# A change to a kernel

A Trainium2 kernel in raw Bass. Each change is traced through the code before it is run; then its result is given, and at the end why.

## The inputs

From the reference program:

~~~python
D_MODEL = 1024
BATCH = 1
SEQ = 512
DEPTH = 4
N_MIXERS = 3
N_A = (DEPTH + 2) // 3
N_B = (DEPTH + 1) // 3
N_C = DEPTH // 3
D_RNN = 1280
A_HEADS = 16
A_HEAD_DIM = D_RNN // A_HEADS
A_CONV = 4
LRU_C = 8.0
D_SGU = D_MODEL
SGU_CHUNK = 128
SGU_GROUPS = 8
SGU_GROUP_DIM = D_SGU // SGU_GROUPS
D_CONV = D_MODEL
C_CONV = 3
D_FF = 4 * D_MODEL
EPS = 1e-6
DEPTH_2 = 1
HEAD_DIM = 64
RWKV_HEADS = 16
RWKV_DIM = RWKV_HEADS * HEAD_DIM
DECAY_LORA = 64
AAA_LORA = 64
GATE_LORA = 160
GN_EPS = HEAD_DIM * 1e-5
RWKV_IN = 3 * RWKV_DIM + DECAY_LORA + AAA_LORA + GATE_LORA
DIL_GROUPS = ((128, 1), (512, 4), (2048, 16))
HEADS_PER_GROUP = 4
ATTN_HEADS = 3 * HEADS_PER_GROUP
ATTN_DIM = ATTN_HEADS * HEAD_DIM
ATTN_OUT_DIM = HEADS_PER_GROUP * HEAD_DIM
IN_SPLITS = (RWKV_DIM, RWKV_DIM, RWKV_DIM, DECAY_LORA, AAA_LORA, GATE_LORA,
             ATTN_DIM, ATTN_DIM, ATTN_DIM, D_MODEL, D_MODEL)
N_IN = RWKV_IN + 3 * ATTN_DIM + 2 * D_MODEL
MEM_LEN = 256
XATTN_HEADS = 4
def setup_inputs(seed=0):
    out = dict(first_inputs(seed))
    for name, value in second_inputs(seed + 1).items():
        if name != "x":
            out[name + "_2"] = value
    return out
def setup_inputs(seed=0):
    import zlib
    import numpy as np
    out = dict(_drawn_inputs(seed))
    spreads = {}
    factors = {'a_gate_a_b': 3.317,
     'norm_mix_g_2': 4.253,
     'a0_2': 4.094,
     'gn_w_2': 8.0,
     'gn_b_2': 8.0,
     'norm_x_g_2': 8.0,
     'norm_mem_g_2': 8.0,
     'norm_ffn_g_2': 11.236,
     'norm_final_g_2': 7.452}
    for name, (base, spread) in spreads.items():
        noise = np.random.default_rng([zlib.crc32(name.encode()), seed]).standard_normal(out[name].shape)
        drawn = base * np.exp(spread * noise) if base else spread * noise
        out[name] = __import__('jax').numpy.asarray(drawn.astype(out[name].dtype))
    for name, factor in factors.items():
        out[name] = (out[name] * factor).astype(out[name].dtype)
    return out
~~~

## The kernel

This version passes the check below. Parts that the changes do not touch are left out, as marked.

~~~python
import math
from contextlib import ExitStack
import concourse.bass as bass
from concourse import mybir
ALU = mybir.AluOpType
ACT = mybir.ActivationFunctionType
AX = mybir.AxisListType
F32 = mybir.dt.float32
F32R = mybir.dt.float32r
P = 128
T = 512
D = 1024
ND = D // P
# ... lines 14 to 20 left out
CH = 64
NC = T // CH
# ... lines 23 to 28 left out
    def __init__(self, name, w, groups, upg, kb, col, row0=0, rhs="x", kind="plain", period=None, swap=False,
                 n=T, only1=False, hook=False):
        self.name, self.w, self.groups, self.upg, self.kb, self.col, self.row0 = name, w, groups, upg, kb, col, row0
        self.rhs, self.kind, self.period, self.swap, self.n, self.only1, self.hook = rhs, kind, period, swap, n, only1, hook
class At:
    def __init__(self, st, i, c, half):
        self.j, self.st, self.c, self.i, self.half_i = i + c, st, c, i, half
    def unit(self, s):
        return self.i * self.st.upg + (self.st.u0 + self.c * self.st.upg + s)
    def slot(self, s):
# ... lines 39 to 60 left out
def build(nc, a, out):
# ... lines 62 to 80 left out
    xh = pers("xh", [P, ND, T], F32R)
    xl = pers("xl", [P, ND, T], F32R)
    ident = pers("ident", [P, P])
    ones = pers("ones", [P, P])
    headones = pers("headones", [P, P])
    rs = pers("rs", [P, T])
    acc = pers("acc", [P, T])
    tmp = pers("tmp", [P, 2, T + 8])
    hf = pers("hf", [P, 2, T])
    sq = hf
# ... lines 91 to 141 left out
    AR = at("AR", 0, [P, NC, NH2, 2, CH])
    BT = at("BT", 32, [P, NC, NH2, CH])
    KT = at("KT", 48, [P, NC, NH2, CH])
    VT = at("VT", 64, [P, NH2, T])
# ... lines 146 to 148 left out
    PCt = at("PC", 94, [P, NC, NH2])
# ... lines 150 to 182 left out
    ps = [ctx.enter_context(nc.psum_tensor(f"ps{i}", [P, T], F32)) for i in range(8)]
    x_spill = nc.dram_tensor("x_spill", [P, ND, T], F32).ap()
    gate_spill = nc.dram_tensor("gate_spill", [16, P, T], F32).ap()
    bonus_spill = nc.dram_tensor("bonus_spill", [ND, P, T], F32).ap()
# ... lines 187 to 191 left out
    evac = sem("tiles_evacuated")
    acted = sem("tiles_acted")
    pooled = sem("pool_done")
    squared = sem("squares_ready")
# ... lines 196 to 200 left out
    def s(name):
        if name not in S:
            S[name] = sem(name)
        return S[name]
    stages = {}
# ... lines 206 to 208 left out
        st = Stage(name, *args, **kw)
        st.u0, st.g0, st.a0, st.q0, st.t0, st.n0 = (count[k] for k in "ugaqtn")
        st.norm = (count["q"], count["n"] - 1)
        back = {"x": ND, "h": 16, "y": 5 * st.upg if st.upg == 2 else ND + 2 * (name == "merge"), "m": None}[st.rhs]
        st.need0 = count["t"] - back if (st.hook or st.rhs in "hy") and back else None
        st.s0 = 8 * count["n"]
        st.nosplit = name in ("l3_mlp_down1", "ffn_down1")
        st.loop = st.kind in ("relu", "resid", "fin", "gelu", "sigm", "scale", "gelusq")
# ... lines 217 to 227 left out
        stages[name] = st
# ... lines 229 to 231 left out
        stages[name] = (count["t"], count["a"])
# ... lines 233 to 236 left out
        stages[name] = (count["q"], count["n"], count["a"], count["t"])
# ... lines 238 to 242 left out
    G_MIX, G_MLP, G_FIN, G_B, G_MIX2, G_X, G_MEM, G_FFN, G_FIN2 = 0, 32, 64, 72, 80, 88, 96, 104, 112
# ... lines 244 to 250 left out
        kind, j = l % 3, l // 3
# ... lines 252 to 293 left out
    def weights(st, j, su):
        if st.kind == "merge":
            return (a["p_rwkv_2"][0], 0, 8, j // 2 * 256) if j % 2 == 0 else (a["p_attn_2"][0], 0, 2, j // 2 * 256)
        return st.w, st.row0 + su * st.kb, st.kb, st.col(j)
    srcs = {"x": (xh, xl), "h": (hh, hl), "y": (yh, yl), "m": (mh, ml)}
    def sp_stage(sp, st):
        def body(p, first):
            for su in range(st.upg):
# ... lines 302 to 304 left out
                sp.dma_start(raw[:, p.slot(su), 0:kb], src).then_inc(landed[p.slot(su)], 16)
        run_groups(sp, st, body)
    def act_split(act, p, su):
        act.wait_ge(landed[p.slot(su)], p.turn(su) * 16 + 16)
        act.wait_ge(units, p.unit(su) + 1)
        nc.scalar.activation(wh[:, p.slot(su)], raw[:, p.slot(su)], ACT.Copy).then_inc(upper, 1)
    def dve_split(dve, p, su):
        dve.wait_ge(upper, p.unit(su) + 1)
        nc.vector.tensor_tensor(wl[:, p.slot(su)], raw[:, p.slot(su)], wh[:, p.slot(su)],
# ... lines 314 to 319 left out
    def pe_stage(pe, st):
        ops = srcs[st.rhs]
        need = (lambda k: st.need0 + k + 1) if st.need0 is not None else None
        def body(p, first):
            banks = [ps[2 * p.pair()], ps[2 * p.pair() + 1]]
            pe.wait_ge(evac, p.group() * 2 + 2)
            for su in range(st.upg):
                slot = p.slot(su)
                kb = st.kb if st.kind != "merge" else (8, 2)[p.c % 2]
                pe.wait_ge(lower, p.unit(su) + 3)
                k0 = su * kb
                terms = ((wh, 0), (wh, 1), (wl, 0))
# ... lines 332 to 345 stand in the diff
                mts = (1,) if st.kind == "lora" and p.c == 1 else (0, 1)
                for k in range(kb):
                    kk = k0 + k
                    if st.kind == "merge" and p.c % 2:
                        kk = ND + k
                    if need and (p.c < 1 or st.kind == "merge"):
# ... lines 352 to 357 stand in the diff
                                                    ops[oi][:, kk, 0:st.n],
                                                    start=k == 0 and su == 0 and n_ == 0,
                                                    stop=k == kb - 1 and su == st.upg - 1 and n_ == 2)
                last.then_inc(units, 1)
            if first:
# ... lines 363 to 370 stand in the diff
        pe.wait_ge(pooled, n[0])
        nc.tensor.matmul(ps[4][:], ones[:], acc[:], start=True, stop=True).then_inc(ssum, 1)
    def act_norm(act, n):
        act.wait_ge(ssum, n[1] + 1)
        nc.scalar.activation(sd[:, 0], ps[4][:], ACT.Sqrt, scale=1.0 / D, bias=small[:, 0:1]).then_inc(rooted, 1)
    def dve_norm(dve, n):
        dve.wait_ge(rooted, n[1] + 1)
        link(nc.vector.reciprocal(rs[:], sd[:, 0]))
    links = [0]
    def link(ins):
        links[0] += 1
        ins.then_inc(chain, 1)
        nc.vector.wait_ge(chain, links[0])
    def col(k, c):
# ... lines 385 to 390 stand in the diff
        def body(p, first):
            split_next(act_split, act, p, st)
            if first:
                act_norm(act, st.norm)
            if custom:
                custom(p)
            for mt in range(2):
                t = p.j * 2 + mt
                if custom or st.kind in ("scale", "resid", "conv4", "tok", "memk", "memv"):
                    continue
                act.wait_ge(evac, p.group() * 2 + 5 + mt)
                if st.kind in ("fin", "gelusq"):
                    act.wait_ge(pooled, p.i * 2 + (st.q0 + 2 * p.c + mt))
                act.wait_ge(evac, 1)
                if st.kind == "relu":
                    nc.scalar.activation(hh[:, bass.ds(t, 1)], tmp[:, mt:mt + 1, 0:T], ACT.Square).then_inc(acted, 1)
                elif st.kind == "fin":
                    if not st.nosplit:
                        nc.scalar.activation(xh[:, bass.ds(t, 1)], x[:, bass.ds(t, 1)], ACT.Copy,
                                             scale=gaincol(st, t)).then_inc(acted, 1)
                    nc.scalar.activation(sq[:, mt:mt + 1], x[:, bass.ds(t, 1)], ACT.Square).then_inc(squared, 1)
                elif st.kind == "gelusq":
                    nc.scalar.activation(dest[:, bass.ds(t, 1)], tmp[:, mt:mt + 1, 0:T], fn).then_inc(acted, 1)
                    act.wait_ge(acted, p.i * 2 + (st.a0 + 2 * p.c + mt + 3))
                    nc.scalar.activation(sq[:, mt:mt + 1], dest[:, bass.ds(t, 1)], ACT.Square).then_inc(squared, 1)
                elif st.kind in ("gelu", "sigm"):
                    nc.scalar.activation(dest[:, bass.ds(t, 1)], tmp[:, mt:mt + 1, 0:T], fn).then_inc(acted, 1)
        run_groups(act, st, body)
    def pool_stage(pool, st):
        if st.kind not in ("relu", "fin", "gelusq"):
            return
        if st.kind in ("fin", "gelusq"):
            pool_norm_start(pool, st.n0)
        def body(p, first):
            for mt in range(2):
                if st.kind == "relu":
                    pool.wait_ge(evac, p.group() * 2 + 5 + mt)
                    nc.gpsimd.tensor_tensor(hf[:, mt], tmp[:, mt, 0:T], tmp[:, mt, 0:T], ALU.mult).then_inc(pooled, 1)
                else:
                    pool.wait_ge(squared, p.i * 2 + (st.s0 + 2 * p.c + mt + 1))
                    pool.wait_ge(pooled, p.i * 2 + (st.q0 + 2 * p.c + mt + 1))
                    nc.gpsimd.tensor_tensor(acc[:], acc[:], sq[:, mt], ALU.add).then_inc(pooled, 1)
# ... lines 433 to 437 left out
    def dve_stage(dve, st, dest=None, custom=None, early=None):
        def body(p, first):
            split_next(dve_split, dve, p, st)
            if first:
                dve_norm(dve, st.norm)
# ... lines 443 to 446 left out
            t0 = p.j * 2
            if custom:
                custom(p, b)
            elif st.kind == "relu":
                for mt in range(2):
                    nc.vector.scalar_tensor_tensor(out=tmp[:, mt, 0:T], in0=ps[b + mt][:], scalar=0.0, in1=rs[:],
                                                   op0=ALU.max, op1=ALU.mult).then_inc(evac, 1)
                for mt in range(2):
                    dve.wait_ge(acted, p.i * 2 + (st.a0 + 2 * p.c + mt + 3))
                    dve.wait_ge(pooled, p.i * 2 + (st.q0 + 2 * p.c + mt + 1))
                    t = t0 + mt
                    nc.vector.tensor_tensor(hl[:, bass.ds(t, 1)], hf[:, mt:mt + 1], hh[:, bass.ds(t, 1)],
                                            ALU.subtract).then_inc(split, 1)
            elif st.kind in ("resid", "fin"):
                for mt in range(2):
                    xt = x[:, bass.ds(t0 + mt, 1)]
                    nc.vector.tensor_tensor(xt, xt, ps[b + mt][:].rearrange("p (a n) -> p a n", a=1),
                                            ALU.add).then_inc(evac, 1)
                if st.kind == "fin" and not st.nosplit:
                    for mt in range(2):
                        t = t0 + mt
                        dve.wait_ge(acted, p.i * 2 + (st.a0 + 2 * p.c + mt + 3))
                        nc.vector.scalar_tensor_tensor(out=xl[:, bass.ds(t, 1)], in0=x[:, bass.ds(t, 1)],
                                                       scalar=gaincol(st, t), in1=xh[:, bass.ds(t, 1)],
                                                       op0=ALU.mult, op1=ALU.subtract).then_inc(split, 1)
            elif st.kind in ("gelu", "sigm", "gelusq", "spill"):
# ... lines 473 to 482 stand in the diff
                                            ps[b + mt][:].rearrange("p (a n) -> p a n", a=1),
                                            rs[:].rearrange("p (a n) -> p a n", a=1), ALU.mult).then_inc(evac, 1)
# ... lines 485 to 495 left out
    GAB, GXB, LAM, CCONV, W0C, A0C, KKC, KAC = 0, 20, 40, 60, 84, 92, 100, 108
# ... lines 497 to 512 left out
    def pool_init(pool):
        pool.sem_inc(lower, 2)
        pool.sem_inc(units, 2)
        pool.sem_inc(evac, 4)
        pool.sem_inc(acted, 2)
        made = s("constants_made")
        nc.gpsimd.memset(ident[:], 0.0).then_inc(made, 1)
        nc.gpsimd.memset(ones[:], 1.0).then_inc(made, 1)
# ... lines 521 to 531 left out
        pool_squares(pool, stages["init"])
    def pool_squares(pool, norm):
        q0, n = norm[0], norm[1]
        pool_norm_start(pool, n)
        for t in range(ND):
            pool.wait_ge(squared, 8 * n + t + 1)
            pool.wait_ge(pooled, q0 + t + 1)
            nc.gpsimd.tensor_tensor(acc[:], acc[:], sq[:, t % 2], ALU.add).then_inc(pooled, 1)
    def pe_init(pe):
# ... lines 541 to 547 left out
        for t in range(ND):
            if t >= 3:
                pe.wait_ge(s("x_set"), t - 2)
# ... lines 551 to 568 stand in the diff
            nc.vector.tensor_copy(prm[i][:, 0:n_rows[i]], ps[7][:, i * P:i * P + n_rows[i]]).then_inc(s("prm_ready"), 1)
        dve.wait_ge(s("prm_ready"), 4)
        nc.vector.tensor_scalar(omu[:, 0:27], prm[3][:, MU:MU + 27], -1.0, 1.0, ALU.mult, ALU.add)
        for t in range(ND):
# ... lines 573 to 583 stand in the diff
        lam = prm[2][:, LAM:LAM + 20]
        lab, e, z, z2, q = (small[:, 4:24], small[:, 24:44], small[:, 44:64], c8[:, 0], c8[:, 1])
# ... lines 586 to 590 left out
        link(nc.vector.reciprocal(z, z))
# ... lines 592 to 599 left out
        link(nc.vector.scalar_tensor_tensor(out=q, in0=q, scalar=2.0, in1=z, op0=ALU.mult, op1=ALU.add))
# ... lines 601 to 613 left out
    def act_upper(act, name, t, f, src=None, to=None):
        act.wait_ge(s(name + "_y"), src if src is not None else t + 1)
        nc.scalar.activation((yh if to is None else to)[:, t], f, ACT.Copy).then_inc(acted, 1)
    def dve_lower_y(dve, name, t, f):
        dve.wait_ge(acted, stages[name][1] + t + 3)
# ... lines 619 to 633 left out
    def dve_conv4(l):
        n, j = f"l{l}", l // 3
        def custom(p, b):
# ... lines 637 to 639 left out
            for mt in range(2):
                t = 2 * p.j + mt
                w = lambda k: col(1, CONVW + (j * 4 + k) * NR + t)
                nc.vector.tensor_tensor(xpad[:, mt, 3:3 + T], ps[b + mt][:], rs[:], ALU.mult).then_inc(evac, 1)
                nc.vector.wait_ge(evac, p.group() * 2 + 5 + mt)
# ... lines 645 to 666 left out
    def act_a(act, l):
        n, j = f"l{l}", l // 3
        for t0 in range(0, NR, 2):
            for t in (t0, t0 + 1):
                act.wait_ge(s("a_band"), done(l) + t + 1)
                b = 4 + 2 * (t % 2)
                nc.scalar.activation(ra[:, t], ps[b][:], ACT.Sigmoid, bias=col(2, GAB + j * NR + t)).then_inc(s("a_gates"), 1)
                nc.scalar.activation(ig[:, t], ps[b + 1][:], ACT.Sigmoid, bias=col(2, GXB + j * NR + t)).then_inc(s("a_gates"), 1)
            if t0 == 0:
                act.wait_ge(s("c8_ready"), 1)
            for t in (t0, t0 + 1):
# ... lines 678 to 680 left out
                nc.scalar.activation(ra[:, t], ra[:, t], ACT.Exp, scale=c8[:, 0, k:k + 1]).then_inc(s("a_exp"), 1)
        for t in range(NR):
            act.wait_ge(s("a_var"), done(l) + t + 1)
            nc.scalar.activation(th[:, t], th[:, t], ACT.Sqrt).then_inc(s("a_root"), 1)
# ... lines 685 to 695 left out
    def act_gate(l):
        n = f"l{l}"
        def custom(p):
            for mt in range(2):
                t = 2 * p.j + mt
                nc.scalar.wait_ge(evac, p.group() * 2 + 5 + mt)
                nc.scalar.activation(ga[:, t], tmp[:, mt, 0:T], ACT.Gelu_apprx_tanh).then_inc(s("a_gelu"), 1)
# ... lines 703 to 709 left out
    def dve_gate(l):
# ... lines 711 to 719 left out
        def custom(p, b):
            j = p.j
            for mt in range(2):
                if j:
                    nc.vector.wait_ge(s("a_gelu"), done(l) + 2 * j - 1 + mt)
                nc.vector.tensor_tensor(tmp[:, mt, 0:T], ps[b + mt][:], rs[:], ALU.mult).then_inc(evac, 1)
# ... lines 726 to 777 left out
    def dve_b(dve, norm):
# ... lines 779 to 783 left out
        dve.wait_ge(acted, stages["l1_u"].a0 + 10)
# ... lines 785 to 794 left out
    def dve_conv3(p, b):
        which, t0 = p.j % 3, p.j // 3 * 2
# ... lines 797 to 799 left out
        for mt in range(2):
            t = t0 + mt
            w = lambda k: col(2, CCONV + k * 8 + t)
            if which == 0:
                nc.vector.tensor_tensor(gcs[:, mt], ps[b + mt][:], rs[:], ALU.mult).then_inc(evac, 1)
            elif which == 1:
                nc.vector.tensor_tensor(tmp[:, mt, 0:T], ps[b + mt][:], rs[:], ALU.mult).then_inc(evac, 1)
                nc.vector.wait_ge(evac, p.group() * 2 + 5 + mt)
                link(nc.vector.tensor_tensor(pc[:, mt, 2:2 + T], tmp[:, mt, 0:T], gcs[:, mt], ALU.mult))
# ... lines 809 to 812 left out
            else:
                nc.vector.tensor_tensor(tmp[:, mt, 0:T], ps[b + mt][:], rs[:], ALU.mult).then_inc(evac, 1)
                nc.vector.wait_ge(evac, p.group() * 2 + 5 + mt)
                nc.vector.tensor_tensor(cv[:, mt], cv[:, mt], tmp[:, mt, 0:T], ALU.mult).then_inc(s("l2_y"), 1)
# ... lines 817 to 842 left out
    MIDPREV = (stages["mid"][0], stages["mid"][1] - 1)
    def dve_mid(dve):
        dve_norm(dve, MIDPREV)
        for t in range(ND):
# ... lines 847 to 854 stand in the diff
                                          rscol[:, tt:tt + 1], None, ALU.mult)
            if tt % 2:
                ins.then_inc(evac, 1)
        dve_attn_scores(nc.vector, after_group(G["v"], p.c))
# ... lines 859 to 865 stand in the diff
        dve.wait_ge(s("rs_turned"), 1)
        nc.vector.tensor_copy(rscol[:, 0:4], ps[5][:, 0:4]).then_inc(s("rs_copied"), 1)
# ... lines 868 to 873 left out
    def pe_attn_slot(pe, k):
        if 0 <= k < NCOMBO:
# ... lines 876 to 878 left out
            if k == 0:
                pe.wait_ge(evac, (stages["k"].g0 + 3) * 2 + 4)
# ... lines 881 to 898 left out
        if 0 <= k - 2 < NCOMBO:
            n = k - 2
            h, i = combos[n]
            if n == 0:
                pe.wait_ge(evac, (stages["v"].g0 + 3) * 2 + 4)
# ... lines 904 to 930 left out
    def dve_attn_probs(dve, k):
        if 0 <= k - 2 < NCOMBO:
# ... lines 933 to 936 left out
            nc.vector.tensor_copy(by4(ya[lo, h // 2])[:, :, i], ps[7][lo, 256 + k % 2 * P:384 + k % 2 * P])\
                .then_inc(s("at_copied"), 1)
        if 0 <= k < NCOMBO:
            r = k % 3
            dve.wait_ge(s("at_exp"), k + 1)
            link(nc.vector.reciprocal(den[:, 3 + r:4 + r], den[:, r:r + 1]))
            nc.vector.tensor_scalar(sc[:, r], sc[:, r], den[:, 3 + r:4 + r], None, ALU.mult).then_inc(s("at_probs"), 1)
    def act_attn_slot(act, k):
        if 0 <= k < NCOMBO:
            r = k % 3
            act.wait_ge(s("at_max"), k + 1)
            act.activation(sc[:, r], sc[:, r], ACT.Exp, scale=0.125,
                           bias=stat[:, 3 + r:4 + r], accum_out=den[:, r:r + 1]).then_inc(s("at_exp"), 1)
        if 0 <= k - 1 < NCOMBO:
# ... lines 951 to 954 left out
            act.activation(pt[:, n % 2, 0:4], ps[6][:].rearrange("p (a n) -> p a n", n=P), ACT.Copy)
            if n:
                act.wait_ge(s("at_pv"), n)
            act.activation(pt[:, n % 2, 4:6], ps[7][:, 0:256].rearrange("p (a n) -> p a n", n=P), ACT.Copy).then_inc(s("at_pt"), 1)
# ... lines 959 to 968 left out
    def act_gates(p):
        act = nc.scalar
# ... lines 971 to 978 stand in the diff
            act.activation(tmp[:, mt, 0:T], tmp[:, mt, 0:T], ACT.Sigmoid).then_inc(acted, 1)
            act.wait_ge(acted, p.st.a0 + t + 3)
            act.dma_start(gate_spill[p.st.first + t], tmp[:, mt, 0:T]).then_inc(s(f"gate_stored{mt}"), 16)
        act_attn_slot(act, k)
    def dve_gates(p, b):
        for mt in range(2):
# ... lines 985 to 991 stand in the diff
            nc.scalar.wait_ge(evac, p.group() * 2 + 5 + mt)
# ... lines 993 to 999 stand in the diff
            nc.vector.scalar_tensor_tensor(out=d, in0=tmp[:, mt, 0:T], scalar=col(3, MU + m), in1=d,
                                           op0=ALU.mult, op1=ALU.add).then_inc(s(done), 1)
    def dve_lora(p, b):
        if p.j == 0:
# ... lines 1004 to 1006 left out
            for mt in range(2):
                nc.vector.wait_ge(s(f"gate_stored{mt}"), 96)
                link(nc.vector.memset(tmp[:, mt, 0:1], 0.0))
            shift_start(p, b, (0, 1))
            shift_end(0, (0, 1), (24, 25), (wda[:], gd[:, 0]), "lora_shifted")
        else:
            nc.vector.memset(small[:, 44:45], 0.0).then_inc(evac, 1)
            nc.vector.wait_ge(s("lora_shifted"), 2)
            shift_start(p, b, (1,))
            shift_end(2, (1,), (26,), (gd[:, 1],), "lora_shifted")
    def act_lora(p):
        act = nc.scalar
        if p.j == 0:
            shift_scale(p, (0, 1), (24, 25), (wda[:], gd[:, 0]))
# ... lines 1021 to 1028 left out
    PT = [[rt[:, 0], rt[:, 1], rt[:, 2], rt[:, 3], rt[:, 4]], [rt[:, 5], rt[:, 6], rt[:, 7], hf[:, 0], hf[:, 1]]]
    rmask = acc
    def c3(t_):
        return t_.rearrange("p (c n) -> p c n", c=NC)
    def rkv_dests(c):
        which, jj = c % 3, c // 3
        qs = (2 * jj, 2 * jj + 1)
        return [(KT[:, :, q, :], AR[:, :, q, 1, :], c3(VT[:, q]))[which] for q in qs], [(8, 0, 16)[which] + q for q in qs]
    def pair_lora(pe, q):
        cs = slice(q * P, q * P + P)
        if q == 0:
            pe.wait_ge(s("lora_landed"), 32)
            pe.wait_ge(s("lora_ready"), 1)
        else:
            pe.wait_ge(s("pair_gates"), 2 * q)
        nc.tensor.matmul(ps[4][:], w2a2[0:64, cs], wda[0:64], start=True, stop=True)
        nc.tensor.matmul(ps[5][:], w2a2[64:P, cs], wda[64:P], start=True, stop=True).then_inc(s("pair_lora"), 1)
# ... lines 1046 to 1085 stand in the diff
        act.wait_ge(s("pair_cum"), q + 1)
        act.activation(t5, t2, ACT.Exp, scale=-LOG_DECAY).then_inc(s("pair_exp"), 1)
# ... lines 1088 to 1164 stand in the diff
        if p.j == 0:
            link(nc.vector.memset(rmask[:], 1.0))
            link(nc.vector.memset(c3(rmask[:])[:, :, 0:1], 0.0))
            nc.vector.wait_ge(s("lora_shifted"), 3)
        else:
            nc.vector.wait_ge(s(("k_shifted", "r_shifted", "v_shifted")[(p.j - 1) % 3]), 2 * ((p.j - 1) // 3) + 2)
        shift_start(p, b, (0, 1))
        for mt in range(2):
# ... lines 1173 to 1178 stand in the diff
        for mt in range(2):
            nc.scalar.wait_ge(evac, p.group() * 2 + 5 + mt)
            nc.scalar.activation(dests[mt], c3(tmp[:, mt, 1:T + 1]), ACT.Copy, scale=omu[:, mu[mt]:mu[mt] + 1])\
# ... lines 1182 to 1184 left out
    cols = lambda q: slice(q * CH, q * CH + CH)
# ... lines 1186 to 1202 left out
    def pool_tokens(pool):
        pool.wait_ge(s("rkv_done"), 1)
        plink(nc.gpsimd.iota(srci[0:64], pattern=[[0, CH]], base=0, channel_multiplier=1))
        plink(nc.gpsimd.iota(srci[64:P], pattern=[[0, CH]], base=0, channel_multiplier=1))
        nc.gpsimd.iota(tgti[:], pattern=[[1, CH]], base=0, channel_multiplier=0).then_inc(s("token_numbers"), 1)
# ... lines 1208 to 1226 left out
    def pe_turns(pe, c):
        tok = slice(c * CH, c * CH + CH)
# ... lines 1229 to 1233 left out
    def pe_products(pe, c, which, banks, done):
        both_halves(range(NH2), lambda h, q: mm(ps[banks[q // 4]][h, q % 4 * P:q % 4 * P + P], (BT, KT)[which][h, c, q],
                                                AR[h, c, q].rearrange("p a n -> p (a n)"), start=True, stop=True)).then_inc(s(done), 1)
    def pe_chunks(pe):
# ... lines 1238 to 1241 left out
        for c in range(NC):
# ... lines 1243 to 1287 left out
            for q in range(NH2):
                for h in HP:
                    mm(ps[OB][h, cols(q)], ST[h, q], AR[h, c, q, 1], start=True, stop=False)
# ... lines 1291 to 1299 left out
    def b3(bank, n_=CH):
# ... lines 1301 to 1303 left out
    def act_turns(act, c):
        for i_, dst in enumerate((Vt, Bt, Kt)):
            act.wait_ge(s("ck_turned"), 3 * c + i_ + 1)
            act.activation(dst[c % 2][:], b3(TURN[i_]), ACT.Copy).then_inc(s("ck_turned_copied"), 1)
    def act_chunks(act):
        act_turns(act, 0)
        for c in range(NC):
            for l in range(1, 6):
                for g in range(2):
                    act.wait_ge(s(f"ck_y{g}"), 5 * c + l)
                    act.activation(half(Yt, g), half(b3(YB[g]), g), ACT.Copy).then_inc(s(f"ck_y_copied{g}"), 1)
                if l in (2, 3):
                    act.wait_ge(s("ck_w0"), 2 * c + l - 1)
                    act.activation(half(W0, l - 2), half(b3(WB[l - 2]), l - 2), ACT.Copy).then_inc(s("ck_w0_copied"), 1)
            for g in range(2):
                act.wait_ge(s("ck_u"), 2 * c + g + 1)
                act.activation(half(U, g), half(b3(UB[g]), g), ACT.Copy).then_inc(s("ck_u_copied"), 1)
            act.wait_ge(s("ck_yout"), c + 1)
            act.activation(VT[:, :, c * CH:c * CH + CH], b3(OB), ACT.Copy).then_inc(s("ck_out"), 1)
            if c == 0:
                act.wait_ge(s("bonus_stored0"), 64)
                act.wait_ge(s("bonus_stored1"), 64)
            if c < NC - 1:
# ... lines 1327 to 1333 stand in the diff
        def masked(dst, banks):
            for g in range(2):
# ... lines 1336 to 1375 left out
    def pe_heads(pe):
        pe.wait_ge(s("g2_landed"), 32)
        def mean(q):
            if q >= 2:
                pe.wait_ge(s("hd_centred"), q - 1)
            mm(ps[(4, 7)[q % 2]][:], headones[:], VT[:, q], start=True, stop=True).then_inc(s("hd_mean"), 1)
# ... lines 1382 to 1394 left out
    def act_heads(act):
        def root(q):
            act.wait_ge(s("hd_centred"), q + 1)
            act.activation(gns[:, 2], VT[:, q], ACT.Square).then_inc(s("hd_squared"), 1)
# ... lines 1399 to 1401 left out
            act.activation(gns[:, q % 2], ps[5][:], ACT.Sqrt, scale=1.0 / 64, bias=small[:, 1:2]).then_inc(s("hd_root"), 1)
# ... lines 1403 to 1407 left out
        for h in range(2):
            act.activation(yh[:, ND + h], ya[:, h], ACT.Copy).then_inc(acted, 1)
    def dve_heads(dve):
# ... lines 1411 to 1415 left out
        for q in range(ND):
# ... lines 1417 to 1425 left out
            nc.vector.tensor_tensor(VT[:, q], VT[:, q], ps[6][:], ALU.mult).then_inc(s("ysplit_y"), 1)
# ... lines 1427 to 1429 left out
        dve.wait_ge(split, stages["ysplit"][0] + ND)
        for h in range(2):
            dve_lower_y(dve, "ysplit", ND + h, ya[:, h])
    def pool_heads(pool):
# ... lines 1434 to 1439 left out
        for q in range(ND):
            if q >= 2:
                pool.wait_ge(s("ysplit_y"), q - 1)
            pool.dma_start(bon[:, q % 2], bonus_spill[q]).then_inc(s(f"bonus_back{q % 2}"), 16)
# ... lines 1444 to 1451 left out
    def dve_merge(p, b):
# ... lines 1453 to 1455 left out
        for mt in range(2):
            t = p.j // 2 * 2 + mt
            if p.j % 2 == 0:
                dve.tensor_tensor(mg[:, t], ps[b + mt][:], gl[:, t], ALU.mult).then_inc(evac, 1)
# ... lines 1460 to 1510 left out
    def dve_kv(p, b):
# ... lines 1512 to 1514 left out
        for mt in range(2):
            nc.vector.tensor_copy(kvs[:, n_ % 2, mt], ps[b + mt][:, 0:MEM]).then_inc(evac, 1)
        dve_attn_scores(nc.vector, after_group(p.st, p.c))
    def pool_kv(pool):
        for n_ in range(8):
            st, j = (stages["memk"], n_) if n_ < 4 else (stages["memv"], n_ - 4)
            pool.wait_ge(evac, (st.g0 + j) * 2 + 6)
            to = kv_spill[:, 2 * j:2 * j + 2] if n_ < 4 else kv_spill[:, 8:16].rearrange("p (t j) n -> p t j n", t=2)[:, :, j]
            pool.dma_start(to, kvs[:, n_ % 2]).then_inc(s(f"kv_stored{n_ % 2}"), 16)
    def pe_cross(pe):
        pe.wait_ge(evac, (stages["wq"].g0 + 4) * 2 + 4)
# ... lines 1526 to 1556 left out
    def act_cross(act):
        for n in range(17):
# ... lines 1559 to 1562 left out
            if n and n % 4 == 0:
# ... lines 1564 to 1567 left out
                for t in range(2):
                    act.activation(ptx[:, t], ps[6 + t][:], ACT.Copy).then_inc(s("cx_pt"), 1)
        for t in range(ND):
            act.wait_ge(s("cx_y"), t + 1)
            act.activation(yh[:, t], qx[:, t], ACT.Copy).then_inc(acted, 1)
    def dve_cross(dve):
# ... lines 1574 to 1593 left out
        for t in range(ND):
            dve.wait_ge(acted, stages["xsplit"][1] + t + 3)
# ... lines 1596 to 1606 left out
    def pool_second(pool):
        pool_squares(pool, G["mid"])
# ... lines 1609 to 1616 left out
    def pe_second(pe):
# ... lines 1618 to 1627 left out
        pe_stage(pe, G["rkv"])
        pe_stage(pe, G["gates2"])
# ... lines 1630 to 1636 left out
        for h in range(2):
            pe_stage(pe, G[f"ffn_up{h}"])
# ... lines 1639 to 1645 stand in the diff
        act_mem(act)
        act_stage(act, G["v"], custom=act_after(G["v"]))
# ... lines 1648 to 1651 left out
        act_stage(act, G["rkv"], custom=act_rkv)
        act_stage(act, G["gates2"], custom=act_gates)
# ... lines 1654 to 1664 left out
    def dve_second(dve):
# ... lines 1666 to 1675 left out
        dve_stage(dve, G["memv"], custom=dve_kv, early=dve_before(G["memv"]))
        dve_stage(dve, G["gates"], custom=dve_gates, early=dve_before(G["gates"]))
# ... lines 1678 to 1684 stand in the diff
        dve_stage(dve, G["merge"], custom=dve_merge)
        dve_msplit(dve)
# ... lines 1687 to 1705 left out
    def dve_final(dve):
        dve_norm(dve, final_norm)
        for t in range(ND):
            nc.vector.scalar_tensor_tensor(out=fo[:, t], in0=x[:, t], scalar=col(0, G_OUT + t), in1=rs[:],
                                           op0=ALU.mult, op1=ALU.mult).then_inc(s("out_scaled"), 1)
    def act_final(act):
        act_norm(act, final_norm)
        for n_ in range(8):
            act.wait_ge(s("out_turned"), n_ + 1)
            nc.scalar.activation(xtok[:, n_ // 2, n_ % 2 * T:n_ % 2 * T + T], ps[4 + n_ % 4][:], ACT.Copy).then_inc(s("out_copied"), 1)
# ... lines 1716 to 1722 left out
    G = stages
# ... lines 1724 to 1730 left out
        for st in order:
# ... lines 1732 to 1846 left out
~~~

## The check

Each version is built for the chip and then run in the instruction-level simulator with its race detector on. The run must end, and the outputs must be finite and agree with the reference within bounds. A version can fail by a data race, a semaphore race, a deadlock, NaN or inf, wrong values, a read of memory that it has not written, or a refusal by the build. The simulator fills memory that was never written with NaN and refuses most reads of bytes that still belong to an earlier tile.

## Change 1, to the kernel above

~~~diff
--- before.py
+++ after.py
@@ -332,14 +332,13 @@
                 if st.swap:
                     nt = 4 if st.rhs == "x" else 2
                     for tt in range(nt):
-                        tok = lambda t: t.rearrange("p (m c) -> p c m", c=4)[:, tt] if st.rhs == "x" else t[:, tt * P:tt * P + P]
                         bank = banks[tt // (nt // 2)]
                         o = bank[:, tt % (nt // 2) * 256:tt % (nt // 2) * 256 + 256]
                         for k in range(kb):
                             if need and tt == 0 and p.c == 0:
                                 pe.wait_ge(split, need(k))
                             for n_, (wt, oi) in enumerate(terms):
-                                last = nc.tensor.matmul(o, tok(ops[oi][:, k]), wt[:, slot, k],
+                                last = nc.tensor.matmul(o, ops[oi][:, k, tt * P:tt * P + P], wt[:, slot, k],
                                                         start=k == 0 and n_ == 0, stop=k == kb - 1 and n_ == 2)
                     last.then_inc(units, 1)
                     continue
@@ -352,6 +351,10 @@
                         pe.wait_ge(split, need(kk))
                     if st.name == "gates" and k == 4:
                         pe_attn_slot(pe, 10 + 2 * p.c)
+                    if st.kind == "rkv" and k == 4:
+                        pe_pairs_within(pe, p.c)
+                    if st.name == "gates2" and k == 4:
+                        pe_pairs_within(pe, 12 + p.c)
                     for mt in mts:
                         for n_, (wt, oi) in enumerate(terms):
                             last = nc.tensor.matmul(banks[mt][:, 0:st.n], wt[:, slot, k, mt * P:mt * P + P],
@@ -363,8 +366,6 @@
                 pe_norm(pe, st.norm)
             if st.kind == "rkv":
                 pe_pairs(pe, p.c)
-            if st.name == "gates2":
-                pe_pairs(pe, 12 + p.c)
             pe_attn_slot(pe, after_group(st, p.c))
         run_groups(pe, st, body)
     def pe_norm(pe, n):
@@ -385,6 +386,8 @@
         return prm[k][:, c:c + 1]
     def by4(t):
         return t.rearrange("p (m c) -> p m c", c=4)
+    def in_classes(t):
+        return t.rearrange("p (c m) -> p m c", c=4)
     def gaincol(st, t):
         return prm[0][:, bass.ds(t + st.gain, 1)]
     def act_stage(act, st, dest=None, fn=None, custom=None):
@@ -473,10 +476,6 @@
                 for mt in range(2):
                     dve.wait_ge(acted, p.i * 2 + (st.a0 + 2 * p.c + mt + 1))
                     nc.vector.tensor_tensor(tmp[:, mt, 0:T], ps[b + mt][:], rs[:], ALU.mult).then_inc(evac, 1)
-            elif st.name in ("q", "k"):
-                for mt in range(2):
-                    nc.vector.tensor_tensor(dest[:, t0 + mt].rearrange("p (c m) -> p m c", c=4), by4(ps[b + mt][:]), by4(rs[:]),
-                                            ALU.mult).then_inc(evac, 1)
             elif st.kind == "scale":
                 for mt in range(2):
                     nc.vector.tensor_tensor(dest[:, bass.ds(t0 + mt, 1)],
@@ -551,18 +550,20 @@
             for c in range(4):
                 last = nc.tensor.transpose(ps[4 + t % 3][:, c * P:c * P + P], xtok[:, c, t * P:t * P + P], ident[:])
             last.then_inc(s("x_turned"), 1)
-    def act_resplit(act, norm, g, first):
+    def act_resplit(act, norm, g, first, place, take):
         q0, n, a0, _ = norm
         for t in range(ND):
             act.wait_ge(s("x_set"), first + t + 1)
-            nc.scalar.activation(xh[:, t], x[:, t], ACT.Copy, scale=col(0, g + t)).then_inc(acted, 1)
+            nc.scalar.activation(place(xh[:, t]), take(x[:, t]), ACT.Copy, scale=col(0, g + t)).then_inc(acted, 1)
             if q0 + t > 0:
                 act.wait_ge(pooled, q0 + t)
-            nc.scalar.activation(sq[:, t % 2], x[:, t], ACT.Square).then_inc(squared, 1)
-    def dve_lower(dve, norm, g, t):
+            nc.scalar.activation(place(sq[:, t % 2]), take(x[:, t]), ACT.Square).then_inc(squared, 1)
+    def dve_lower(dve, norm, g, t, place, take):
         dve.wait_ge(acted, norm[2] + t + 3)
-        nc.vector.scalar_tensor_tensor(out=xl[:, t], in0=x[:, t], scalar=col(0, g + t), in1=xh[:, t],
+        nc.vector.scalar_tensor_tensor(out=place(xl[:, t]), in0=take(x[:, t]), scalar=col(0, g + t), in1=place(xh[:, t]),
                                        op0=ALU.mult, op1=ALU.subtract).then_inc(split, 1)
+    def as_is(t):
+        return t
     def dve_init(dve):
         dve.wait_ge(s("rows_turned"), 1)
         for i in range(4):
@@ -573,11 +574,11 @@
             dve.wait_ge(s("x_turned"), t + 1)
             nc.vector.tensor_copy(x[:, t], ps[4 + t % 3][:]).then_inc(s("x_set"), 1)
             if t:
-                dve_lower(dve, stages["init"], G_MIX, t - 1)
-        dve_lower(dve, stages["init"], G_MIX, ND - 1)
+                dve_lower(dve, stages["init"], G_MIX, t - 1, as_is, as_is)
+        dve_lower(dve, stages["init"], G_MIX, ND - 1, as_is, as_is)
     def act_init(act):
         act.wait_ge(s("prm_ready"), 4)
-        act_resplit(act, stages["init"], G_MIX, 0)
+        act_resplit(act, stages["init"], G_MIX, 0, as_is, as_is)
         act.wait_ge(s("lambda_abs"), 1)
         nc.scalar.activation(small[:, 24:44], small[:, 4:24], ACT.Exp, scale=-1.0).then_inc(s("lambda_exp"), 1)
     def dve_softplus(dve):
@@ -847,8 +848,8 @@
             nc.vector.scalar_tensor_tensor(out=x[:, t], in0=x[:, t], scalar=col(0, G_FIN + t), in1=rs[:],
                                            op0=ALU.mult, op1=ALU.mult).then_inc(s("x_set"), 1)
             if t:
-                dve_lower(dve, stages["mid"], G_MIX2, t - 1)
-        dve_lower(dve, stages["mid"], G_MIX2, ND - 1)
+                dve_lower(dve, stages["mid"], G_MIX2, t - 1, in_classes, by4)
+        dve_lower(dve, stages["mid"], G_MIX2, ND - 1, in_classes, by4)
     def dve_tok(p, b):
         for tt in range(4):
             ins = nc.vector.tensor_scalar(vt[:, tt, p.j * 256:p.j * 256 + 256], ps[b + tt // 2][:, tt % 2 * 256:tt % 2 * 256 + 256],
@@ -859,7 +860,7 @@
     def pe_rscol(pe):
         pe.wait_ge(evac, stages["q"].g0 * 2 + 6)
         for tt in range(4):
-            last = nc.tensor.matmul(ps[5][:, tt:tt + 1], rs[0:1, :].rearrange("p (m c) -> p c m", c=4)[:, tt], ones[0:1, 0:1],
+            last = nc.tensor.matmul(ps[5][:, tt:tt + 1], rs[0:1, tt * P:tt * P + P], ones[0:1, 0:1],
                                     start=True, stop=True)
         last.then_inc(s("rs_turned"), 1)
     def dve_rscol(dve):
@@ -971,8 +972,6 @@
         k = after_group(p.st, p.c)
         if p.st.name == "gates":
             act_attn_slot(act, k - 1)
-        else:
-            act_pairs(act, 12 + p.c)
         for mt in range(2):
             t = p.j * 2 + mt
             act.wait_ge(evac, p.group() * 2 + 5 + mt)
@@ -985,7 +984,9 @@
             n_ = p.st.first // 2 + p.j
             if n_:
                 nc.vector.wait_ge(s(f"gate_stored{mt}"), 16 * n_)
-            nc.vector.tensor_tensor(tmp[:, mt, 0:T], ps[b + mt][:], rs[:], ALU.mult).then_inc(evac, 1)
+            nc.vector.tensor_tensor(by4(tmp[:, mt, 0:T]), in_classes(ps[b + mt][:]), in_classes(rs[:]), ALU.mult).then_inc(evac, 1)
+        if p.st.name == "gates2":
+            dve_late(nc.vector, 12 + p.c)
         dve_attn_scores(nc.vector, after_group(p.st, p.c))
     def shift_scale(p, mts, mu, dests):
         for mt, m, d in zip(mts, mu, dests):
@@ -993,7 +994,7 @@
             nc.scalar.activation(d, tmp[:, mt, 1:T + 1], ACT.Copy, scale=omu[:, m:m + 1]).then_inc(s("shift_scaled"), 1)
     def shift_start(p, b, mts):
         for mt in mts:
-            nc.vector.tensor_tensor(tmp[:, mt, 1:T + 1], ps[b + mt][:], rs[:], ALU.mult).then_inc(evac, 1)
+            nc.vector.tensor_tensor(by4(tmp[:, mt, 1:T + 1]), in_classes(ps[b + mt][:]), in_classes(rs[:]), ALU.mult).then_inc(evac, 1)
     def shift_end(n0, mts, mu, dests, done):
         for e, (mt, m, d) in enumerate(zip(mts, mu, dests)):
             nc.vector.wait_ge(s("shift_scaled"), n0 + e + 1)
@@ -1046,40 +1047,44 @@
     def pair_sum(pe, q):
         pe.wait_ge(s("pair_kk"), q + 1)
         if q:
-            pe.wait_ge(s("pair_root"), q)
+            pe.wait_ge(s("pair_max"), q)
         nc.tensor.matmul(ps[6][:], headones[:], PT[q % 2][4], start=True, stop=True).then_inc(s("pair_sum"), 1)
     def pair_bonus(pe, q):
         pe.wait_ge(s("pair_rk"), q + 1)
         if q:
             pe.wait_ge(s("pair_bonus"), q)
         nc.tensor.matmul(ps[7][:], headones[:], PT[q % 2][0], start=True, stop=True).then_inc(s("pair_rksum"), 1)
-    def pe_pairs(pe, c):
+    def pe_pairs_within(pe, c):
         jj, w = c // 3, c % 3
         if w == 0:
             if jj:
                 pair_bonus(pe, 2 * jj - 2)
-            if jj < 4:
-                pair_lora(pe, 2 * jj)
+            else:
+                pair_lora(pe, 0)
+        elif w == 1 and jj:
+            pair_bonus(pe, 2 * jj - 1)
+        elif w == 2:
+            pair_sum(pe, 2 * jj + 1)
+    def pe_pairs(pe, c):
+        jj, w = c // 3, c % 3
+        if w == 0:
+            pair_lora(pe, 2 * jj + 1)
         elif w == 1:
-            if jj:
-                pair_bonus(pe, 2 * jj - 1)
-            if jj < 4:
-                pair_sum(pe, 2 * jj)
-                pair_lora(pe, 2 * jj + 1)
-        else:
-            pair_sum(pe, 2 * jj + 1)
+            pair_sum(pe, 2 * jj)
+        elif jj < 3:
+            pair_lora(pe, 2 * jj + 2)
     def act_gates_of(act, q):
         t1, t4 = PT[q % 2][0], PT[q % 2][2]
         act.wait_ge(s("pair_lora"), q + 1)
         if q >= 2:
-            act.wait_ge(s(f"bonus_stored{q % 2}"), 16 * (q // 2))
-            act.wait_ge(s("pair_pooled"), 3 * q - 3)
+            act.wait_ge(s("pair_rksum"), q - 1)
+            act.wait_ge(s("pair_pooled"), 5 * q - 5)
         act.activation(t1, ps[4][:], ACT.Sigmoid, bias=col(2, W0C + q)).then_inc(s("pair_gates"), 1)
         act.activation(t4, ps[5][:], ACT.Sigmoid, bias=col(2, A0C + q)).then_inc(s("pair_gates"), 1)
     def act_square(act, q):
         act.wait_ge(s("k_shifted"), q + 1)
         if q >= 2:
-            act.wait_ge(s("pair_rk"), q - 1)
+            act.wait_ge(s(f"bonus_stored{q % 2}"), 16 * (q // 2))
         act.activation(c3(PT[q % 2][4]), KT[:, :, q, :], ACT.Square, scale=col(2, KKC + q)).then_inc(s("pair_kk"), 1)
     def act_decay(act, q):
         t2, t5 = PT[q % 2][1], PT[q % 2][3]
@@ -1088,77 +1093,88 @@
         act.wait_ge(s("pair_exp"), 2 * q + 1)
         act.activation(t2, t2, ACT.Exp, scale=LOG_DECAY).then_inc(s("pair_exp"), 1)
     def act_root(act, q):
-        act.wait_ge(s("pair_sum"), q + 1)
-        act.activation(PT[q % 2][4], ps[6][:], ACT.Sqrt).then_inc(s("pair_root"), 1)
+        t6 = PT[q % 2][4]
+        act.wait_ge(s("pair_max"), q + 1)
+        act.activation(t6, t6, ACT.Ln).then_inc(s("pair_root"), 1)
+        act.wait_ge(s("pair_root"), 2 * q + 1)
+        act.activation(t6, t6, ACT.Exp, scale=-0.5).then_inc(s("pair_root"), 1)
     def act_pairs(act, c):
         jj, w = c // 3, c % 3
-        if w == 1 and jj < 4:
+        if w == 0:
             act_gates_of(act, 2 * jj)
+            act_decay(act, 2 * jj)
+        elif w == 1:
+            act_gates_of(act, 2 * jj + 1)
             act_square(act, 2 * jj)
-        elif w == 2:
-            act_gates_of(act, 2 * jj + 1)
+            act_decay(act, 2 * jj + 1)
+        else:
             act_square(act, 2 * jj + 1)
-            act_decay(act, 2 * jj)
             act_root(act, 2 * jj)
-        elif w == 0 and jj:
-            act_decay(act, 2 * jj - 1)
-            act_root(act, 2 * jj - 1)
+            act_root(act, 2 * jj + 1)
     def dve_cum(dve, q):
         t1, t2 = PT[q % 2][0], PT[q % 2][1]
         dve.wait_ge(s("pair_gates"), 2 * q + 1)
         if q >= 2:
-            dve.wait_ge(s("pair_pooled"), 3 * q - 3)
+            dve.wait_ge(s("pair_pooled"), 5 * q - 5)
         nc.vector.tensor_tensor_scan(t2, rmask[:], t1, 0.0, ALU.mult, ALU.add).then_inc(s("pair_cum"), 1)
+    def dve_max(dve, q):
+        dve.wait_ge(s("pair_sum"), q + 1)
+        nc.vector.tensor_scalar(PT[q % 2][4], ps[6][:], 1e-24, None, ALU.max).then_inc(s("pair_max"), 1)
     def dve_keys(dve, q):
         t1, t2, t4, t5, t6 = PT[q % 2]
         r, k = AR[:, :, q, 1, :], KT[:, :, q, :]
-        dve.wait_ge(s("pair_root"), q + 1)
+        dve.wait_ge(s("k_shifted"), q + 1)
+        dve.wait_ge(s("pair_root"), 2 * q + 2)
+        link(nc.vector.scalar_tensor_tensor(out=c3(t6), in0=k, scalar=col(2, KKC + q), in1=c3(t6), op0=ALU.mult, op1=ALU.mult))
+        dve.wait_ge(s("pair_gates"), 2 * q + 2)
         dve.wait_ge(s("pair_cum"), q + 1)
-        link(nc.vector.tensor_scalar(t1, t6, 1e-12, None, ALU.max))
-        link(nc.vector.reciprocal(t1, t1))
-        dve.wait_ge(s("k_shifted"), q + 1)
-        link(nc.vector.scalar_tensor_tensor(out=c3(t6), in0=k, scalar=col(2, KKC + q), in1=c3(t1), op0=ALU.mult, op1=ALU.mult))
-        dve.wait_ge(s("pair_gates"), 2 * q + 2)
         nc.vector.tensor_tensor(t1, t6, t4, ALU.mult).then_inc(s("pair_ka"), 1)
         dve.wait_ge(s("pair_exp"), 2 * q + 2)
         nc.vector.scalar_tensor_tensor(out=AR[:, :, q, 0, 1:CH], in0=c3(t6)[:, :, 1:CH], scalar=-1.0, in1=c3(t5)[:, :, 0:CH - 1],
                                        op0=ALU.mult, op1=ALU.mult)
-        nc.vector.tensor_scalar(AR[:, :, q, 0, 0:1], c3(t6)[:, :, 0:1], -1.0, None, ALU.mult)
-        nc.vector.tensor_copy(PCt[:, :, q:q + 1], c3(t5)[:, :, CH - 1:CH])
         link(nc.vector.tensor_scalar(t4, t4, -1.0, col(2, KAC + q), ALU.add, ALU.mult))
         link(nc.vector.scalar_tensor_tensor(out=c3(t4), in0=c3(t4), scalar=1.0, in1=k, op0=ALU.add, op1=ALU.mult))
         dve.wait_ge(s("r_shifted"), q + 1)
-        dve.wait_ge(s("pair_pooled"), 3 * q + 1)
+        dve.wait_ge(s("pair_pooled"), 5 * q + 1)
         nc.vector.scalar_tensor_tensor(out=c3(t1), in0=r, scalar=col(3, RKC + q), in1=c3(t4), op0=ALU.mult, op1=ALU.mult)\
             .then_inc(s("pair_rk"), 1)
     def dve_bonus(dve, q):
         dve.wait_ge(s("pair_rksum"), q + 1)
         dve.wait_ge(s("v_shifted"), q + 1)
-        nc.vector.tensor_tensor(PT[q % 2][0], ps[7][:], VT[:, q], ALU.mult).then_inc(s("pair_bonus"), 1)
+        dve.wait_ge(s("pair_pooled"), 5 * q + 3)
+        nc.vector.tensor_tensor(PT[q % 2][4], ps[7][:], VT[:, q], ALU.mult).then_inc(s("pair_bonus"), 1)
     def dve_pairs(dve, c):
         jj, w = c // 3, c % 3
-        if w == 2:
-            if jj:
-                dve_bonus(dve, 2 * jj - 1)
+        if w == 0:
             if jj < 4:
                 dve_cum(dve, 2 * jj)
-        elif w == 0 and jj:
-            dve_keys(dve, 2 * jj - 2)
-            dve_cum(dve, 2 * jj - 1)
-        elif w == 1 and jj:
-            dve_bonus(dve, 2 * jj - 2)
-            dve_keys(dve, 2 * jj - 1)
+            if jj:
+                dve_keys(dve, 2 * jj - 1)
+        elif w == 1 and jj < 4:
+            dve_cum(dve, 2 * jj + 1)
+        elif w == 2:
+            dve_max(dve, 2 * jj)
+            dve_keys(dve, 2 * jj)
+            dve_max(dve, 2 * jj + 1)
+    def dve_late(dve, c):
+        jj, w = c // 3, c % 3
+        if w < 2 and jj:
+            dve_bonus(dve, 2 * jj - 2 + w)
     def pool_pairs(pool):
         for q in range(ND):
             t1, t2, t4, t5, t6 = PT[q % 2]
             pool.wait_ge(s("pair_ka"), q + 1)
             pool.wait_ge(s("pair_exp"), 2 * q + 2)
             nc.gpsimd.tensor_tensor(BT[:, :, q, :], c3(t1), c3(t2), ALU.mult).then_inc(s("pair_pooled"), 1)
+            nc.gpsimd.tensor_scalar(AR[:, :, q, 0, 0:1], c3(t6)[:, :, 0:1], -1.0, None, ALU.mult).then_inc(s("pair_pooled"), 1)
+            nc.gpsimd.tensor_copy(PCt[:, :, q:q + 1], c3(t5)[:, :, CH - 1:CH]).then_inc(s("pair_pooled"), 1)
             pool.wait_ge(s("pair_rk"), q + 1)
             nc.gpsimd.tensor_tensor(AR[:, :, q, 1, :], AR[:, :, q, 1, :], c3(t5), ALU.mult).then_inc(s("pair_pooled"), 1)
             nc.gpsimd.tensor_tensor(KT[:, :, q, :], c3(t4), c3(t2), ALU.mult).then_inc(s("pair_pooled"), 1)
-            pool.wait_ge(s("pair_bonus"), q + 1)
-            pool.dma_start(bonus_spill[q], PT[q % 2][0]).then_inc(s(f"bonus_stored{q % 2}"), 16)
+            if q % 2:
+                for e in (q - 1, q):
+                    pool.wait_ge(s("pair_bonus"), e + 1)
+                    pool.dma_start(bonus_spill[e], PT[e % 2][4]).then_inc(s(f"bonus_stored{e % 2}"), 16)
     def dve_rkv(p, b):
         dests, mu = rkv_dests(p.j)
         which, jj = p.j % 3, p.j // 3
@@ -1173,6 +1189,7 @@
             nc.vector.wait_ge(s("shift_scaled"), 3 + 2 * p.j + mt + 1)
             nc.vector.scalar_tensor_tensor(out=dests[mt], in0=c3(tmp[:, mt, 0:T]), scalar=col(3, MU + mu[mt]), in1=dests[mt],
                                            op0=ALU.mult, op1=ALU.add).then_inc(s(("k_shifted", "r_shifted", "v_shifted")[which]), 1)
+        dve_late(nc.vector, p.j)
     def act_rkv(p):
         act_pairs(nc.scalar, p.j)
         dests, mu = rkv_dests(p.j)
@@ -1327,7 +1344,7 @@
                 act_turns(act, c + 1)
     def dve_chunks(dve):
         dve_chunk_masks(dve)
-        dve.wait_ge(s("pair_pooled"), 3 * ND)
+        dve.wait_ge(s("pair_pooled"), 5 * ND)
         nc.vector.memset(small[:, 44:45], 0.0).then_inc(s("chunk_masks"), 1)
         bc = lambda m, n_: m.unsqueeze(1).to_broadcast([P, n_, CH])
         pair = mk[:, 0:2].unsqueeze(1).to_broadcast([P, 4, 2, CH])
@@ -1639,7 +1656,7 @@
             pe_stage(pe, G[f"ffn_down{h}"])
     def act_second(act):
         act_norm(act, MIDPREV)
-        act_resplit(act, G["mid"], G_MIX2, ND)
+        act_resplit(act, G["mid"], G_MIX2, ND, in_classes, by4)
         act_mem_norm(act)
         act_stage(act, G["q"])
         act_stage(act, G["k"])
@@ -1678,7 +1695,6 @@
         dve_stage(dve, G["lora"], custom=dve_lora)
         dve_stage(dve, G["rkv"], custom=dve_rkv, early=lambda p: dve_pairs(dve, p.j))
         dve_stage(dve, G["gates2"], custom=dve_gates, early=lambda p: dve_pairs(dve, 12 + p.j))
-        dve_pairs(dve, 14)
         nc.vector.memset(small[:, 45:46], 0.0).then_inc(s("rkv_done"), 1)
         dve_chunks(dve)
         dve_heads(dve)
~~~

### Trace

**Step 1. Hunks in order.**
- `pe_stage` swap: the stationary slice of `xh`/`xl` becomes contiguous; `tok` is removed.
- `pe_stage` k loop: `pe_pairs_within` is added at `k == 4` for rkv and gates2 (ps4 to ps7); the gates2 `pe_pairs` call is removed.
- `in_classes` is a new view; the q/k branch is removed.
- `act_resplit`, `dve_lower`: `place`/`take` views on `xh`, `xl`, `sq`. init passes `as_is`, mid passes `in_classes, by4`.
- `pe_rscol`: contiguous slices of `rs`.
- `act_gates`: its `act_pairs` call is removed. `dve_gates`, `shift_start`: permuted evacuation into `tmp`; `dve_late` added.
- Pair pipeline: new order on PE, ACT and DVE. New semaphore `pair_max`; `pair_root` counts 2 per pair, `pair_pooled` 5; the bonus moves from t1 to t6 (`PT[..][4]`).
- `dve_chunks` waits for `5 * ND`; `dve_pairs(dve, 14)` is removed.

**Step 2. Is the token order consistent?** At mid, `in_classes(xh[:, t])` receives `by4(x[:, t])`, both [128, 128, 4]. Element (m, c) goes from column 4m+c to column 128c+m. `sq`, and hence `acc` and `rs`, get the same order. The swap slice `tt*P:tt*P+P` is class tt, which the removed `tok` view picked. q and k used to be written through `(c m)` from `by4(ps)`; `ps` is now already in that order, so a plain product gives the same layout. `dve_gates` and `shift_start` return to natural order through `by4(tmp)` from `in_classes(ps)` and `in_classes(rs)`. With tmp[:, mt, 1:T+1], 512 columns split as 128 by 4. The orders agree.

**Step 3. PE order.** For c=0, `pair_lora(0)` runs inside the group and `pair_lora(1)` after it, waiting `pair_gates` 2. c=1 has `pair_sum(0)` after. c=2 has `pair_sum(1)` inside and `pair_lora(2)` after. c=3 has `pair_bonus(0)` inside and `pair_lora(3)` after. At c=11 only `pair_sum(7)` remains; c=12 and 13 give bonuses 6 and 7. Each q is covered once. Group banks are ps0 to ps3, so ps4 to ps7 do not meet them.

**Step 4. Does the new order deadlock?** At c=2 DVE runs max(0), keys(0), max(1). keys(0) needs `pair_root` 2, which ACT's root(0) gives after `pair_max` 1. It also needs `pair_pooled` 1, which needs only `pair_ka` and `pair_exp`. max(1) needs `pair_sum` 2, issued inside PE group 2 after `pair_kk` 2 and `pair_max` 1. At c=3 ACT's gates_of(2) needs `pair_rksum` 1 (PE inside group 3, after `pair_rk` 1) and `pair_pooled` 5. At c=4 square(2) needs `bonus_stored0` 16; the pool stores e=0 after bonus(0), which DVE did at the end of c=3, before it waits for bonus(1). At the end, q=7 has `pair_bonus` 8 from c=13. No cycle shows in printed lines.

**Step 5. t6 and ps6.** `dve_max` moves ps6 to t6; `pair_sum(q)` waits `pair_max` q before overwriting ps6. The bonus overwrites t6 after `pair_pooled` 5q+3, that is, after the pool's read of t6 for `AR`. The next write to t6, `act_square`, waits for the store. The Ln input is at least 1e-24, so it is finite. The moved pool operations use SBUF only.

**Step 6. Who writes `rmask` before its first read?** `dve_cum` reads it:
`nc.vector.tensor_tensor_scan(t2, rmask[:], t1, 0.0, ALU.mult, ALU.add)`.
Before, cum(0) ran at `w == 2`, so at c=2. Now `if w == 0: if jj < 4: dve_cum(dve, 2 * jj)` runs it at c=0. It comes through `early=lambda p: dve_pairs(dve, p.j)`. The mask is set by `if p.j == 0: link(nc.vector.memset(rmask[:], 1.0))` and the zeroing of each 64-column head, inside `dve_rkv`, which is the `custom` of the same group. The diff adds no earlier write.

**Step 7. Can `early` come after `custom`?** The line that calls `early` is not printed; its name and the gap just before `t0 = p.j * 2` and `custom(p, b)` place it ahead of the custom body. Within `dve_pairs(0)` only `pair_gates` 1 is waited for, from `act_gates_of(0)` after `pair_lora(0)`; that does not depend on the memset. So cum(0) runs on whatever `rmask = acc` holds.

**Step 8. What does `acc` hold?** It is a written persistent tile: the pool accumulates `acc + sq`, and the norm matmul reads it. That history is ordered through `pooled`, `ssum` and `rooted`, so the early read is neither unwritten nor plainly a race. For the mid norm its columns are sums of eight squares of normalised values, about 8 rather than 1 or 0. Later norm work might have replaced them, but no printed line makes them the mask.

**Step 9. Effect.** The recurrence is state = acc·state + t1, over 512 columns with no reset. With factors near 8, fp32 overflows after about 43 columns. Even a sum in the hundreds is enough: `act_decay` then takes `Exp` of t2 with `scale=LOG_DECAY`, giving inf, and t5 with the opposite sign, giving 0. `BT` and `KT` of q=0 take t2 as a factor, so inf spreads, and products with zero become NaN. cum(1), at c=1, follows the memset and is sound.

**Step 10. Weighing.** The layout change and the semaphore counts hold. The moved cum(0) reads a mask one step before it is built, on every schedule if `early` precedes `custom`. Overflow is the expected first symptom; finite wrong values are the weaker alternative, should `acc` hold small numbers.

Verdict before the run: it produces NaN or inf (chance of passing: 5 in 100).

### Result

The version produced NaN or inf.

~~~text
NonfiniteError: rt_112 has 59487 nonfinite elements, 90.76995849609375%
~~~

## Trying a fix

Step 6 found it. The 59487 nonfinite elements of `rt_112` are 90.77 percent of one 128 by 512 tile, about 465 columns per partition, which fits step 9's overflow near column 43. The mask must precede `dve_cum` for q=0, so its build moves into `dve_pairs`.

~~~diff
--- before.py
+++ after.py
@@ -1148,4 +1148,7 @@
         if w == 0:
             if jj < 4:
+                if c == 0:
+                    link(nc.vector.memset(rmask[:], 1.0))
+                    link(nc.vector.memset(c3(rmask[:])[:, :, 0:1], 0.0))
                 dve_cum(dve, 2 * jj)
             if jj:
@@ -1180,6 +1183,4 @@
         which, jj = p.j % 3, p.j // 3
         if p.j == 0:
-            link(nc.vector.memset(rmask[:], 1.0))
-            link(nc.vector.memset(c3(rmask[:])[:, :, 0:1], 0.0))
             nc.vector.wait_ge(s("lora_shifted"), 3)
         else:
~~~

Both memsets now finish, through `link`, before the first scan on the same engine, so every 64-column chunk starts from zero. The earlier norm reads of `acc` stay ordered through `rooted`, and no semaphore total changes. The remaining risk is a fault that the early stop hid: a race in the reordered pair pipeline, where `rt` or ps4 to ps7 may still be in use by left-out lines. The printed waits of the pairs look complete. Chance of passing: 80 in 100.

The patched version passed the check.

The pass confirms that building the mask ahead of the first scan cures the fault; the patched version was not run on a chip. The patch takes back no part of the change and adds no wait beyond the two links, which only move. By the program order of the Vector engine the end of the last `dve_lora` branch should also do. The forecast's ordering of the earlier `acc` reads through `rooted` rests partly on left-out lines; the race detector reported nothing there.

## Why change 1 failed

The rule comes from the code: the write of the reset mask must have finished before the first scan reads it; here both stand on one engine, and `link` gives the wait. Before the change `dve_cum(0)` stood at `w == 2`, so it first ran in group 2, two groups after the `custom` body of group 0 had built the mask through `link`. A chip would take the same stale factors, so it would be harmed too; not run.

The trace in hindsight. Step 6 decided it. The counts hold on recounting: a factor of 8 passes fp32 range after about 43 columns, against about 47 finite on average in the message, so the true factors are likely somewhat smaller. Step 7 rested on the left-out line that calls `early`; the result and the repair support its order. Step 8's factor of about 8 was a guess at what `acc` held, and step 9's "hundreds" leaned on a `LOG_DECAY` that is not printed. The doubt left in step 10, finite wrong values, is settled by the message. The order and semaphore counts of steps 2 to 5 are borne out in the simulator by the patched version, which differs only in where the memsets stand.

To carry over. When a pipelined step is moved to an earlier group, list every operand it reads and find the one-time setup that writes each, including setup that sits in the same group's later callback and buffers that alias older data.
